# A change to a kernel

A Trainium2 kernel in Tile. Each change is traced through the code before it is run; then its result is given, and at the end why.

## The inputs

From the reference program:

~~~python
D_MODEL = 1024
BATCH = 1
SEQ = 256
DEPTH = 2
GRID_W = 64
CTX_LEN = 256
HEAD_DIM = 64
HGRN_HEADS = 4
HGRN_DK = 64
HGRN_DV = 64
HGRN_CHUNK = 64
HGRN_QK = HGRN_HEADS * HGRN_DK
HGRN_W = HGRN_HEADS * HGRN_DV
LB_MIN = 1e-6
NA_HEADS = 4
NA_WIN_ROWS = 8
NA_WIN_COLS = 16
NA_KEY_COLS = 2 * NA_WIN_COLS
NA_W = NA_HEADS * HEAD_DIM
SWA_Q_HEADS = 8
SWA_KV_HEADS = 2
SWA_GROUP = SWA_Q_HEADS // SWA_KV_HEADS
SWA_WINDOW = 128
SWA_BLOCK = 128
SWA_W = SWA_Q_HEADS * HEAD_DIM
SWA_KV_W = SWA_KV_HEADS * HEAD_DIM
ROPE_BASE = 10000.0
MIX_W = HGRN_W + NA_W + SWA_W
IN_W = 3 * HGRN_QK + 2 * HGRN_W + 3 * NA_W + SWA_W + 2 * SWA_KV_W
N_EXPERTS = 16
N_GROUPS = 4
TOP_K = 2
D_EXPERT = 512
LN_EPS = 1e-5
RMS_EPS = 1e-6
NEG = -1e30
kernel_name = 'hybrid_hgrn2_natten_swa_moe_dit'
F32 = jnp.float32
_drawn_inputs = setup_inputs
def setup_inputs(seed: int = 0) -> dict:
    key = jax.random.key(seed)
    ks = jax.random.split(key, 21)
    nrm = jax.random.normal
    beta = (8.0 * DEPTH) ** -0.25
    d = D_MODEL
    return {
        'x': nrm(ks[0], (BATCH, SEQ, d), F32),
        'c': nrm(ks[1], (BATCH, d), F32),
        'ctx': nrm(ks[2], (BATCH, CTX_LEN, d), F32),
        'c_ctx': nrm(ks[3], (d,), F32),
        'w_ada': nrm(ks[4], (DEPTH, d, 6 * d), F32) * (0.5 * d ** -0.5),
        'b_ada': nrm(ks[5], (DEPTH, 6 * d), F32) * 0.02,
        'w_in': nrm(ks[6], (DEPTH, d, IN_W), F32) * d ** -0.5,
        'lb_logits': nrm(ks[7], (DEPTH, 2, HGRN_QK), F32),
        'hgrn_norm': 1.0 + 0.1 * nrm(ks[8], (DEPTH, HGRN_DV), F32),
        'na_rpb': 0.02 * nrm(ks[9], (DEPTH, NA_HEADS, 2 * NA_WIN_ROWS - 1, 2 * NA_WIN_COLS - 1), F32),
        'swa_sink': nrm(ks[10], (DEPTH, SWA_Q_HEADS), F32),
        'w_out': nrm(ks[11], (DEPTH, MIX_W, d), F32) * (MIX_W ** -0.5 * beta),
        'ln1_g': 1.0 + 0.1 * nrm(ks[12], (DEPTH, d), F32),
        'ln1_b': 0.02 * nrm(ks[13], (DEPTH, d), F32),
        'ln2_g': 1.0 + 0.1 * nrm(ks[14], (DEPTH, d), F32),
        'ln2_b': 0.02 * nrm(ks[15], (DEPTH, d), F32),
        'w_router': nrm(ks[16], (d, N_EXPERTS), F32) * d ** -0.5,
        'router_bias': 0.01 * nrm(ks[17], (N_EXPERTS,), F32),
        'w_gate': nrm(ks[18], (DEPTH, N_EXPERTS, d, D_EXPERT), F32) * d ** -0.5,
        'w_up': nrm(ks[19], (DEPTH, N_EXPERTS, d, D_EXPERT), F32) * d ** -0.5,
        'w_down': nrm(ks[20], (DEPTH, N_EXPERTS, D_EXPERT, d), F32) * (D_EXPERT ** -0.5 * beta),
    }
def setup_inputs(seed=0):
    import zlib
    import numpy as np
    out = dict(_drawn_inputs(seed))
    spreads = {}
    factors = {'ctx': 4.136,
     'b_ada': 3.148,
     'lb_logits': 3.161,
     'hgrn_norm': 5.998,
     'na_rpb': 200.0,
     'swa_sink': 8.0,
     'router_bias': 2.704}
    for name, (base, spread) in spreads.items():
        noise = np.random.default_rng([zlib.crc32(name.encode()), seed]).standard_normal(out[name].shape)
        drawn = base * np.exp(spread * noise) if base else spread * noise
        out[name] = __import__('jax').numpy.asarray(drawn.astype(out[name].dtype))
    for name, factor in factors.items():
        out[name] = (out[name] * factor).astype(out[name].dtype)
    return out
~~~

## The kernel

This version passes the check below. Parts that the changes do not touch are left out, as marked.

~~~python
from contextlib import ExitStack
import numpy as np
import concourse.bass as bass
import concourse.tile as tile
from concourse import mybir
F32 = mybir.dt.float32
F32R = mybir.dt.float32r
BF16 = mybir.dt.bfloat16
I32 = mybir.dt.int32
U32 = mybir.dt.uint32
U8 = mybir.dt.uint8
AF = mybir.ActivationFunctionType
OP = mybir.AluOpType
AX = mybir.AxisListType
P = 128
D = 1024
KB = 8
NX = 256
NT = 512
DEPTH = 2
NE = 16
POOL_EVERY = 8
FE = 512
ALPHA = (2.0 * DEPTH) ** 0.25
LN_EPS = 1e-5
RMS_EPS = 1e-6
LB_MIN = 1e-6
NEG = -1e30
HUGE = 3.0e38
BIG = 1024.0
CAPS = (128, 96)
C_ID, C_BLK, C_ROT = 0, 128, 256
C_COS, C_SIN = 384, 640
C_SWA = 896
C_IOTA = 1920
C_PIDX = 2048
C_LT = 2049
C_W = 2065
T_TRI, T_MSK, T_W = 0, 128, 128 + 7 * 128
K = 256
PIECE = 8 * K
G_X, G_B, G_C, G_D, G_E = 0, 16 * K, 32 * K, 48 * K, 96 * K
N_E = 4
G_W = G_E + N_E * PIECE
def _constants():
    c = np.zeros((P, C_W), np.float32)
    i = np.arange(P)
    c[:, C_ID:C_ID + P] = np.eye(P)
    c[:, C_BLK:C_BLK + P] = (i[:, None] // 64 == i[None, :] // 64) / 64.0
    rot = np.zeros((P, P), np.float32)
    for m in range(P):
        if m % 32 < 16:
            rot[m + 16, m] = -1.0
        else:
            rot[m - 16, m] = 1.0
    c[:, C_ROT:C_ROT + P] = rot
    inv = (np.float32(10000.0) ** (-np.arange(16, dtype=np.float32) / np.float32(16))).astype(np.float32)
    t = np.arange(NX)
    pos = np.where((i % 64 < 32)[:, None], (t // 64)[None, :], (t % 64)[None, :]).astype(np.float32)
    ang = pos * inv[i % 16][:, None]
    c[:, C_COS:C_COS + NX] = np.cos(ang)
    c[:, C_SIN:C_SIN + NX] = np.sin(ang)
    for qb in range(2):
        q = qb * P + i
        k = np.arange(NX)
        c[:, C_SWA + qb * 512:C_SWA + qb * 512 + NX] = np.where(
            np.abs(q[:, None] - k[None, :]) <= 128, 0.0, NEG)
    c[:, C_IOTA:C_IOTA + P] = i[None, :] + 1
    c[:, C_PIDX] = i
    c[:, C_LT:C_LT + 16] = (np.arange(4)[None, :] < np.arange(4)[:, None]).reshape(1, 16)
    w = np.zeros((P, T_W), np.float32)
    w[:, T_TRI:T_TRI + P] = i[:, None] < i[None, :]
    m = w[:, T_MSK:].reshape(P, 7, P)
    s, t = i[:, None], i[None, :]
    for n, b in enumerate((8, 16, 32, 64)):
        m[:, n] = (s // (2 * b) == t // (2 * b)) & (s // b != t // b)
    m[:, 4] = (s // 8 == t // 8) & (s <= t)
    m[:, 5] = (s // 8 == t // 8) & (s > t)
    m[:, 6] = s == t
    w[:, T_MSK:] = m.reshape(P, 7 * P)
    return c, w
COLS = ["nk0", "nq0", "nv0", "nk1", "nq1", "nv1", "af0", "ab0", "aq0", "ai0", "ag0", "sk", "sv", "sq0", "sq1",
        "sq2", "sq3", "af1", "ab1", "aq1", "ai1", "ag1"]
def _columns():
    base = {"aq": 0, "af": 256, "ab": 512, "ai": 768, "ag": 1024, "nq": 1280, "nk": 1536, "nv": 1792}
    a = lambda lo, n: list(range(lo, lo + n))
    out = []
    for c in COLS:
        if c == "sk":
            out += a(2560, 128)
        elif c == "sv":
            out += a(2688, 128)
        elif c[:2] == "sq":
            j = int(c[2])
            out += a(2048 + 64 * j, 64) + a(2048 + 64 * (j + 4), 64)
        else:
            out += a(base[c[:2]] + 128 * int(c[2]), 128)
    return out
def _layout(inp):
    g = {k: np.asarray(v) for k, v in inp.items()}
    o = {}
    o["xc"] = np.concatenate([g["x"][0], g["ctx"][0]], axis=0)
    o["cc"] = np.stack([g["c"][0], g["c_ctx"]], axis=-1).reshape(P, KB * 2)
    w = g["w_ada"].reshape(DEPTH, P, KB, 6, P, 2, 4)
    o["w_ada"] = w.transpose(0, 3, 5, 1, 2, 6, 4).reshape(DEPTH, 12, P, KB * 512)
    o["b_ada"] = g["b_ada"].reshape(DEPTH, 6, P, KB).transpose(2, 0, 1, 3).reshape(P, DEPTH * 6 * KB)
    w = g["w_in"][:, :, _columns()].reshape(DEPTH, P, KB, 11, 2, P)
    o["w_in"] = w.transpose(0, 3, 1, 4, 2, 5).reshape(DEPTH, 11, P, PIECE)
    rows = list(range(512))
    for j in range(4):
        rows += list(range(512 + 64 * j, 576 + 64 * j)) + list(range(512 + 64 * (j + 4), 576 + 64 * (j + 4)))
    w = g["w_out"][:, rows, :].reshape(DEPTH, 4, 2, P, D)
    o["w_out"] = w.transpose(0, 1, 3, 2, 4).reshape(DEPTH, 4, P, PIECE)
    lnv = np.stack([g["ln1_g"], g["ln1_b"], g["ln2_g"], g["ln2_b"]], axis=1)
    o["lnr"] = lnv.reshape(DEPTH * 4, D)
    o["lnv"] = lnv.reshape(DEPTH, 4, P, KB).transpose(2, 0, 1, 3).reshape(P, DEPTH * 4 * KB)
    o["lbl"] = g["lb_logits"].reshape(DEPTH, 2, 2, P).transpose(3, 0, 1, 2).reshape(P, DEPTH * 4)
    o["hnorm"] = np.concatenate([g["hgrn_norm"], g["hgrn_norm"]], axis=1).T
    o["sink"] = np.broadcast_to(g["swa_sink"].reshape(1, DEPTH * 8), (P, DEPTH * 8))
    o["w_router"] = g["w_router"].reshape(P, KB * NE)
    o["rbias"] = np.broadcast_to(g["router_bias"].reshape(1, NE), (P, NE))
    rpb = g["na_rpb"]
    q = np.arange(NX)
    qr, qc = q // 64, q % 64
    cs = np.clip(qc - 8, 0, 48)
    dr = np.clip(qr[None, :] - qr[:, None] + 7, 0, 14)
    dc = np.clip(qc[None, :] - qc[:, None] + 15, 0, 30)
    inside = (qc[None, :] >= cs[:, None]) & (qc[None, :] < cs[:, None] + 16)
    b = np.where(inside[None, None], rpb[:, :, dr, dc], np.float32(NEG))
    o["nabias"] = b.reshape(DEPTH, 4, 2, P, NX).transpose(0, 3, 2, 1, 4).reshape(DEPTH, P, 8 * NX)
    for n in ("w_gate", "w_up"):
        o[n] = g[n].reshape(DEPTH * NE, P, KB * FE)
    o["w_down"] = g["w_down"].reshape(DEPTH * NE, P, 4 * D)
    o["consts"], o["consts2"] = _constants()
    return {k: np.ascontiguousarray(v) for k, v in o.items()}
class _Builder:
    def __init__(self, tc, ap, out, dbg=None, caps=CAPS):
        self.tc, self.nc, self.ap, self.out, self.dbg, self.caps = tc, tc.nc, ap, out, dbg or {}, caps
    def dump(self, name, t):
        if name in self.dbg:
            self.nc.sync.dma_start(self.dbg[name], t)
    def run(self):
        tc = self.tc
        with ExitStack() as ctx:
            pool = lambda name, bufs, **k: ctx.enter_context(tc.tile_pool(name=name, bufs=bufs, **k))
            self.cp = pool("const", 1)
            self.sp = pool("scratch", 2)
            self.ps = pool("ps", 8, space=bass.MemoryType.PSUM)
            self.dp = pool("dram", 1, space=bass.MemoryType.DRAM)
            self.G = self.cp.tile([P, G_W], F32, name="G")
            self.GR = self.cp.tile([P, 48 * K], F32R, name="GR")
            full = lambda o, n: self.G[:, o:o + KB * n].rearrange("p (k t) -> p k t", k=KB)
            self.x = full(G_X, NT)
            self.ys = [full(G_X, NT), full(G_X + 8 * K, NX)]
            self.xt = [self.g(G_X + tb * D, D) for tb in range(4)]
            v = lambda o: self.GR[:, o:o + 16 * K].rearrange("p (k t) -> p k t", k=KB)
            self.Fh, self.Fl = v(0), v(16 * K)
            self.lastw = None
            self.nsp = self.ne = self.nsub = self.pool_every = 0
            self.setup()
            for l in range(DEPTH):
                self.h2d = self.dp.tile([NX if l else NT, D], F32, name=f"h2d{l}")
                self.mixer(l)
                self.moe(l)
    def g(self, off, n):
        return self.G[:, off:off + n]
    def bank(self, name):
        return self.ps.tile([P, 512], F32, tag="bank", name=name)
    def st(self, name, n, dt=F32, bufs=2):
        return self.sp.tile([P, n], dt, tag=name, name=name, bufs=bufs)
    def spiece(self, src):
        t = self.g(G_E + (self.ne % N_E) * PIECE, PIECE)
        self.ne += 1
        self.late(self.nc.sync.dma_start(t, src))
        return t
    def late(self, ld):
        if self.lastw:
            self.tc.add_manual_dep(ld.ins, self.lastw.ins.name, mybir.DependencyInfo(
                mybir.DependencyClass.NoSync, mybir.DependencyReason.DATA), reason="behind the last expert")
    def split(self, raw):
        n = raw.shape[1]
        u = n // 512
        base, m = self.srange
        if self.nsp % m + u > m:
            self.nsp += m - self.nsp % m
        o = base + (self.nsp % m) * 1024
        self.nsp += u
        hi, lo = self.GR[:, o:o + n], self.GR[:, o + n:o + 2 * n]
        self.nc.scalar.copy(hi, raw)
        self.nsub += 1
        eng = self.nc.gpsimd if self.pool_every and self.nsub % self.pool_every == 0 else self.nc.vector
        eng.tensor_sub(lo, raw, hi.bitcast(F32))
        return hi, lo
    def setup(self):
        nc, ap, cp = self.nc, self.ap, self.cp
        small = {"cc": KB * 2, "b_ada": DEPTH * 48, "lnv": DEPTH * 32, "lbl": DEPTH * 4, "hnorm": DEPTH,
                 "sink": DEPTH * 8, "w_router": KB * NE, "rbias": NE}
        self.s = {k: cp.tile([P, n], F32, name="s_" + k) for k, n in small.items()}
        con = self.con = cp.tile([P, C_W], F32, name="con")
        self.ident = con[:, C_ID:C_ID + P]
        nc.scalar.dma_start(self.s["cc"], ap["cc"])
        nc.scalar.dma_start(con[:, 0:P], ap["consts"][:, 0:P])
        nc.scalar.dma_start(self.s["b_ada"], ap["b_ada"])
        self.sT = cp.tile([P, KB, 32], F32, name="sT")
        nc.vector.memset(self.sT, 0.0)
        cc = self.s["cc"].rearrange("p (k s) -> p k s", s=2)
        nc.scalar.activation(self.sT[:, :, 0:2], cc, AF.Sigmoid)
        nc.vector.tensor_mul(self.sT[:, :, 0:2], self.sT[:, :, 0:2], cc)
        self.mod = [cp.tile([P, 6, KB, 2], F32, name=f"mod{i}") for i in range(DEPTH)]
        aw = [self.g(o, 2 * PIECE) for o in (G_D, G_D + 2 * PIECE, G_D + 4 * PIECE, G_B)]
        xin = [self.g(G_C + 4 * K * i, D) for i in range(4)]
        load = lambda n, s, h: nc.sync.dma_start(aw[n], ap["w_ada"][0, 2 * s + h])
        load(0, 1, 0)
        for tb in range(4):
            nc.sync.dma_start(xin[tb], ap["xc"][tb * P:(tb + 1) * P, :])
        load(1, 0, 0)
        self.first = [self.spiece(ap["w_in"][0, i]) for i in (0, 1)]
        load(2, 1, 1)
        self.first.append(self.spiece(ap["w_in"][0, 2]))
        load(3, 0, 1)
        nc.sync.dma_start(con[:, P:], ap["consts"][:, P:])
        for k in small:
            if k not in ("cc", "b_ada"):
                nc.sync.dma_start(self.s[k], ap[k])
        self.ada(0, 1, 0, aw[0])
        for tb in range(4):
            xv = xin[tb].rearrange("t (p k) -> t k p", k=KB)
            for h in range(2):
                pb = self.bank(f"xtp{tb}{h}")
                for k in range(4):
                    nc.tensor.transpose(pb[:, k * P:(k + 1) * P], xv[:, h * 4 + k, :], self.ident)
                src = pb.rearrange("p (k t) -> p k t", k=4)
                dst = self.x[:, h * 4:h * 4 + 4, tb * P:(tb + 1) * P]
                if h:
                    nc.scalar.copy(dst, src)
                else:
                    nc.vector.tensor_copy(dst, src)
        self.ada(0, 0, 0, aw[1])
        self.aw = aw
    def setup2(self):
        nc, ap, cp, con = self.nc, self.ap, self.cp, self.con
        c2 = self.g(G_B + 3 * D, T_W)
        nc.scalar.dma_start(c2, ap["consts2"])
        self.tri = cp.tile([P, P], BF16, name="tri")
        nc.vector.tensor_copy(self.tri, c2[:, T_TRI:T_TRI + P])
        mk = cp.tile([P, 7, P], U8, name="masks")
        nc.vector.tensor_copy(mk, c2[:, T_MSK:].rearrange("p (a b) -> p a b", a=7))
        self.mask = mk
        self.Sd = cp.tile([P, 512], F32, name="Sd")
        nc.gpsimd.memset(self.Sd, 0.0)
        self.lt = cp.tile([P, 4, 4], BF16, name="lt")
        nc.vector.tensor_copy(self.lt, con[:, C_LT:C_LT + 16].rearrange("p (i j) -> p i j", i=4))
        self.one = cp.tile([P, P], BF16, name="one")
        nc.vector.memset(self.one, 1.0)
        self.eps = cp.tile([P, 1], F32, name="eps")
        nc.vector.memset(self.eps, RMS_EPS)
        self.nsink = cp.tile([P, DEPTH * 8], F32, name="nsink")
        nc.vector.tensor_scalar_mul(self.nsink, self.s["sink"], -1.0)
        lb = self.s["lbl"]
        t = cp.tile([P, 4, 4], F32, name="lbt")
        self.lb = cp.tile([P, DEPTH, 4], F32, name="lb")
        self.lb1m = cp.tile([P, DEPTH, 4], F32, name="lb1m")
        nc.vector.tensor_max(t[:, 0], lb[:, 0:4], lb[:, 4:8])
        nc.vector.tensor_sub(t[:, 1], lb[:, 0:4], t[:, 0])
        nc.vector.tensor_sub(t[:, 2], lb[:, 4:8], t[:, 0])
        nc.scalar.activation(t[:, 1:3], t[:, 1:3], AF.Exp)
        nc.vector.tensor_add(t[:, 3], t[:, 1], t[:, 2])
        nc.vector.reciprocal(t[:, 3], t[:, 3])
        nc.vector.tensor_mul(t[:, 1], t[:, 1], t[:, 3])
        nc.vector.tensor_mul(t[:, 2], t[:, 2], t[:, 3])
        nc.vector.tensor_sub(self.lb[:, 0], t[:, 1], t[:, 1])
        nc.vector.tensor_add(t[:, 2], t[:, 2], t[:, 1])
        nc.vector.tensor_sub(self.lb[:, 1], t[:, 2], t[:, 1])
        nc.vector.tensor_scalar_max(self.lb, self.lb, LB_MIN)
        nc.vector.tensor_scalar(self.lb1m, self.lb, -1.0, 1.0, op0=OP.mult, op1=OP.add)
    def ada(self, l, s, hf, w=None):
        nc = self.nc
        if w is None:
            src = self.ap["w_ada"][l, 2 * s + hf]
            w = [self.spiece(src[:, i * PIECE:(i + 1) * PIECE]) for i in range(2)]
        else:
            w = [w[:, 0:PIECE], w[:, PIECE:2 * PIECE]]
        pb = self.bank("ada")
        for kb in range(KB):
            g = 32 * (kb % 4)
            nc.tensor.matmul(pb[g:g + 32, :], self.sT[:, kb, :], w[kb // 4][:, (kb % 4) * 512:(kb % 4 + 1) * 512],
                             start=kb < 4, stop=kb >= 4, tile_position=(0, g))
        ev = self.st("vt", 512)
        nc.scalar.copy(ev, pb)
        pt = self.bank("adaT")
        for k in range(4):
            nc.tensor.transpose(pt[:, k * P:(k + 1) * P], ev[:, k * P:(k + 1) * P], self.ident)
        red = self.st("adar", 8).rearrange("p (k s) -> p k s", s=2)
        nc.vector.tensor_reduce(red, pt.rearrange("p (k g s) -> p k s g", k=4, g=4)[:, :, 0:2, :], axis=AX.X,
                                op=OP.add)
        o = (l * 6 + s) * KB + 4 * hf
        b = self.s["b_ada"][:, o:o + 4]
        nc.vector.tensor_tensor(self.mod[l][:, s, 4 * hf:4 * hf + 4], red, b[:, :, None].to_broadcast([P, 4, 2]),
                                op=OP.add)
    def block(self, pb, w, kbs, t, first, last):
        hi, lo = w
        for n, kb in enumerate(kbs):
            c = slice(n * P, (n + 1) * P)
            for i, (a, m) in enumerate(((hi, self.Fh), (hi, self.Fl), (lo, self.Fh))):
                self.nc.tensor.matmul(pb[:, t], a[:, c], m[:, kb, t], start=first and n == 0 and i == 0,
                                      stop=last and n == len(kbs) - 1 and i == 2)
    def ncols(self, c):
        return self.nq if c[:2] in ("aq", "ag", "nq", "sq") else NT
    def start0(self):
        nc = self.nc
        cols = COLS[:6]
        sc = self.st("sc1", 16).rearrange("p (k s) -> p k s", s=2)
        pbs = {}
        post = None
        for part in range(2):
            ks = range(4 * part, 4 * part + 4)
            nc.vector.tensor_scalar_add(sc[:, ks[0]:ks[-1] + 1], self.mod[0][:, 1, ks[0]:ks[-1] + 1], 1.0)
            for kb in ks:
                h = self.st("tmp", 512)
                for c in range(2):
                    t = slice(c * NX, c * NX + NX)
                    nc.vector.tensor_scalar(h[:, t], self.x[:, kb, t], sc[:, kb, c:c + 1],
                                            self.mod[0][:, 0, kb, c:c + 1], op0=OP.mult, op1=OP.add)
                nc.scalar.copy(self.Fh[:, kb], h)
                nc.vector.tensor_sub(self.Fl[:, kb], h, self.Fh[:, kb].bitcast(F32))
            for i, c in enumerate(cols):
                if not part:
                    pbs[c] = self.bank(c)
                o = (i % 2) * 1024 + 512 * part
                self.block(pbs[c], self.split(self.first[i // 2][:, o:o + 512]), ks, slice(0, NT), part == 0, part == 1)
                if part:
                    nxt = self.evict(0, c, pbs[c])
                    if post:
                        post()
                    post = nxt
                elif i in (1, 4):
                    s = int(i == 1)
                    self.ada(0, s, 1, self.aw[3 - s])
        post()
        self.setup2()
    def start1(self):
        self.first = []
        cols = COLS[:6]
        post = None
        for g in (0, 2, 4):
            for i in range(g, g + 2):
                if i % 2 == 0:
                    self.first.append(self.spiece(self.ap["w_in"][1, i // 2]))
            ws = [self.split(self.first[i // 2][:, (i % 2) * 1024:(i % 2 + 1) * 1024]) for i in range(g, g + 2)]
            pbs = [self.bank(c) for c in cols[g:g + 2]]
            for h in range(2):
                for i in range(2):
                    c = cols[g + i]
                    if h and self.ncols(c) == NX:
                        continue
                    self.block(pbs[i], ws[i], range(KB), slice(h * NX, (h + 1) * NX), True, True)
            for i in range(2):
                nxt = self.evict(1, cols[g + i], pbs[i])
                if post:
                    post()
                post = nxt
        post()
    def proj(self, l, cols, fills=0):
        post = None
        for c in cols:
            i = COLS.index(c)
            if i % 2 == 0:
                self.wi = self.spiece(self.ap["w_in"][l, i // 2])
            pb = self.bank(c)
            w = self.split(self.wi[:, (i % 2) * 1024:(i % 2 + 1) * 1024])
            self.block(pb, w, range(KB), slice(0, self.ncols(c)), True, True)
            nxt = self.evict(l, c, pb)
            if post:
                post()
            post = nxt
            yield
            if i % 2 and fills:
                fills -= 1
                self.fill()
        if post:
            post()
    def fill(self, n=1):
        for _ in range(n):
            if self.adas:
                a = self.adas.pop(0)
                self.ada(*a)
                if a[1:] == (5, 1):
                    self.vectors(a[0])
    def mixer(self, l):
        self.srange, self.nsp = (32 * K, 4), 0
        nc, ap = self.nc, self.ap
        last = l == DEPTH - 1
        nq = self.nq = NX if last else NT
        B, C, Dg = G_B, G_C, G_D
        self.qn = [self.g(B + b * 512, 512) for b in range(2)]
        self.kn = [self.g(B + 1024 + b * 512, 512) for b in range(2)]
        self.vn = self.g(B + 2048, 1024).rearrange("p (t c) -> p t c", t=4)
        self.ks = self.g(B + 3072, 512)
        self.vs = self.g(B + 3584, 512).rearrange("p (t c) -> p t c", t=4)
        self.qs = [self.g(C + j * 512, 512) for j in range(4)]
        self.nb = self.g(C + 2048, 2048).rearrange("p (a k) -> p a k", a=8)
        self.hv = self.g(Dg + 24 * K, 1024).rearrange("p (t c) -> p t c", t=4)
        self.y = self.ys[l]
        self.wi = None
        self.direct = False
        self.npp = self.npt = 0
        self.late(nc.sync.dma_start(self.nb.rearrange("p a k -> p (a k)"), ap["nabias"][l]))
        self.adas = [(l, s, h) for s in (2, 4, 3, 5) for h in range(2)]
        if l == 0:
            self.adas += [(1, s, h) for s in (1, 0) for h in range(2)]
        def args(j):
            if j < 2:
                return (self.qn[j], self.kn[j],
                        lambda hh, k: self.vn[:, k, j * P + 64 * hh:j * P + 64 * hh + 64], 2 + j, None)
            o = l * 8 + j - 2
            return (self.qs[j - 2], self.ks, lambda hh, k: self.vs[:, k, 64 * hh:64 * hh + 64], 2 + j,
                    [self.nsink[:, o:o + 1], self.nsink[:, o + 4:o + 5]])
        def ux(*js):
            for j in js:
                yield from self.heads_x(*args(j), na=j if j < 2 else None)
        def uc(*js):
            for j in js:
                if not last:
                    yield from self.heads_c(*args(j))
        def fills(n):
            for _ in range(n):
                self.fill()
                yield
        def weave(*gs):
            live = list(gs)
            while live:
                for p in list(live):
                    for _ in range(p[1]):
                        if p in live and next(p[0], StopIteration) is StopIteration:
                            live.remove(p)
        pj = lambda a, b, n=0: self.proj(l, COLS[a:b], n)
        if l == 0:
            self.start0()
        else:
            self.start1()
        weave((pj(6, 12, 3), 1), (ux(0, 1), 2))
        weave((self.hgrn(l, 0), 2), (pj(12, 16, 2), 1), (uc(0, 1), 1))
        weave((pj(16, 22, 2), 1), (ux(2, 3), 2))
# ... lines 444 to 464 left out
    def ysplit(self, b, c):
        t = slice(c * NX, (c + 1) * NX)
        self.nc.scalar.copy(self.Fh[:, b, t], self.y[:, b, t])
        self.nc.vector.tensor_sub(self.Fl[:, b, t], self.y[:, b, t], self.Fh[:, b, t].bitcast(F32))
    def out_y(self, py, yb, c):
        t = slice(c * NX, (c + 1) * NX)
        if self.direct:
            self.nc.scalar.copy(self.Fh[:, yb, t], py[:, :NX])
            self.nc.vector.tensor_sub(self.Fl[:, yb, t], py[:, :NX], self.Fh[:, yb, t].bitcast(F32))
        else:
            self.nc.scalar.copy(self.y[:, yb, t], py[:, :NX])
    def vectors(self, l):
# ... lines 477 to 490 left out
        self.wA = self.sp.tile([P, 2, KB, NE], F32, tag="wA", name="wA", bufs=1)
# ... lines 492 to 499 left out
        self.vd = self.dp.tile([8, D], F32, name=f"vd{l}")
        nc.scalar.dma_start(self.vd[:, :].rearrange("r (p k) -> p r k", k=KB),
                            md.rearrange("p r c k -> p (r c) k"))
    def vload(self, dst, row):
        self.late(self.nc.sync.dma_start(dst, row.to_broadcast([P, D])))
        return dst
    def xres(self, c):
        for tb in range(2 * c, 2 * c + 2):
            self.nc.sync.dma_start(self.xt[tb], self.ap["xc"][tb * P:(tb + 1) * P, :])
    def vecs(self, l):
        vd, lnr = self.vd, self.ap["lnr"]
        rows = [("g1", 0, vd[0:1, :]), ("A2", 0, vd[2:3, :]), ("B2", 0, vd[4:5, :]), ("g1", 1, vd[1:2, :]),
                ("l1g", 0, lnr[4 * l:4 * l + 1, :]), ("l1b", 0, lnr[4 * l + 1:4 * l + 2, :]),
                ("A2", 1, vd[3:4, :]), ("B2", 1, vd[5:6, :])]
        self.V = {}
        for i, (n, c, r) in enumerate(rows):
            if i == 4:
                yield
            if l == 0 or c == 0:
                self.V[n, c] = self.vload(self.g((G_D if i < 4 else G_C) + i % 4 * D, D), r)
    def outproj(self, l, c):
        nc = self.nc
# ... lines 522 to 524 left out
        def mm(n, tb, w):
            kb = order[n]
            t = slice(c * NX + tb * P, c * NX + tb * P + P)
            for h in range(2):
                m = slice(h * 512, (h + 1) * 512)
                for i, (a, b) in enumerate(((self.Fh, w[0]), (self.Fl, w[0]), (self.Fh, w[1]))):
                    nc.tensor.matmul(pbs[tb][h], a[:, kb, t], b[:, m], start=n == 0 and i == 0,
                                     stop=n == KB - 1 and i == 2)
# ... lines 533 to 559 left out
    def normed(self, z, sm, junk):
        nc = self.nc
        nmu, vs = self.st("nmu", 1, bufs=4), self.st("vs", 1, bufs=4)
        nc.vector.tensor_scalar_mul(nmu, sm, -1.0 / D)
        nc.scalar.activation(junk, z, AF.Square, bias=nmu, accum_out=vs)
        rstd = self.rsqrt(vs)
        nc.vector.tensor_scalar(z, z, nmu, rstd, op0=OP.add, op1=OP.mult)
    def ln1(self, l, c):
# ... lines 568 to 571 left out
        for tb in range(2):
            g = 2 * c + tb
            z, h2 = self.g(G_B + g * D, D), self.g(G_D + (4 + tb) * D, D)
            for h in range(2):
                m = slice(h * 512, (h + 1) * 512)
# ... lines 577 to 582 left out
            if g == self.nq // P - 1:
                nc.scalar.activation(self.st("sg", 1), z[:, 0:1], AF.Sigmoid)
            hT = self.g(G_D + (6 + tb) * D, D)
            zv = z.rearrange("t (p k) -> t k p", k=KB)
            for h in range(2):
# ... lines 588 to 599 left out
            tt(h2, h2, V["B2", c], op=OP.add)
            nc.sync.dma_start(self.h2d[g * P:(g + 1) * P, :], h2)
            nc.gpsimd.tensor_mul(self.xt[g], z, V["l1g", 0])
            nc.gpsimd.tensor_add(self.xt[g], self.xt[g], V["l1b", 0])
            yield
    def evict(self, l, c, pb):
        nc = self.nc
        n = self.ncols(c)
        if c[0] == "a":
            b = int(c[2])
            arr = lambda k: self.g(G_D + k * 512, 512)
            d = {"af": 0, "ab": 1}.get(c[:2])
            if d is not None:
# ... lines 613 to 641 left out
    def vtrans(self, pb, dst):
        nc = self.nc
        t = self.st("vt", 512)
        nc.scalar.copy(t, pb)
        def post():
            pt = self.bank("vT")
            for tb in range(4):
                nc.tensor.transpose(pt[:, tb * P:(tb + 1) * P], t[:, tb * P:(tb + 1) * P], self.ident)
            nc.scalar.copy(dst, pt.rearrange("t (b c) -> t b c", b=4))
        return post
    def rope(self, v):
        nc, con = self.nc, self.con
        pr = self.bank("rot")
        nc.tensor.matmul(pr[:, :NX], con[:, C_ROT:C_ROT + P], v, start=True, stop=True)
        t = self.st("tmp", 512)[:, :NX]
        nc.vector.tensor_tensor(t, pr[:, :NX], con[:, C_SIN:C_SIN + NX], op=OP.mult)
        nc.vector.tensor_tensor(v, v, con[:, C_COS:C_COS + NX], op=OP.mult)
        nc.vector.tensor_add(v, v, t)
    def hgrn(self, l, b):
        nc, nq = self.nc, self.nq
        arr = lambda k: self.g(G_D + k * 512, 512)
        I, J, k0, k1, q, sg, X, E = (arr(i) for i in range(8))
        kk = (k0, k1)
        lv = [self.g(G_D + 16 * K + i * 512, 512) for i in range(4)]
        tt = nc.vector.tensor_tensor
        flat = lambda t, c, n: t[:, :n].rearrange("p (n h c) -> p n h c", h=2, c=c)
# ... lines 668 to 672 left out
        S = self.g(G_D + 28 * K, 1024)
        nc.gpsimd.memset(S, 0.0)
        S = [S[:, g * 512:g * 512 + nq] for g in range(2)]
# ... lines 676 to 678 left out
        def grow(c):
            n = NT // (2 * c)
            mul = lambda o, v: tt(o, o, v.to_broadcast([P, n, c]), op=OP.mult)
            mul(lo(X, c), up(I, c)[:, :, c - 1:c])
            mul(up(I, c), lo(I, c)[:, :, c - 1:c])
            mul(up(E, c), lo(J, c)[:, :, 0:1])
            mul(lo(J, c), up(J, c)[:, :, 0:1])
        def lev(kt, qt):
            pbs = [self.bank("lev") for g in range(2)]
            for c in range(nch):
                for g in range(2):
                    nc.tensor.matmul(pbs[g][:, cs[c]], kt[rows[g], cs[c]], qt[rows[g], cs[c]], start=True, stop=True)
            return pbs
        def put(dst, m, pb):
            nc.vector.copy_predicated(ch(dst), self.mask[:, m, None, :].to_broadcast([P, nch, P]), ch(pb[:, :nq]))
# ... lines 694 to 731 left out
        V = lambda c, g: self.hv[:, c, b * P + 64 * g:b * P + 64 * g + 64]
        order = ([2, 3, 0, 1], [3, 2, 1, 0])
        st = {}
        for d in range(2):
# ... lines 736 to 748 left out
            for n in (1, 2):
                c = order[d][n]
                F = I[:, c * P + P - 1:c * P + P] if d == 0 else J[:, c * P:c * P + 1]
# ... lines 752 to 776 left out
    def softmax_end(self, nm, ls, sinks):
        nc = self.nc
        if sinks:
            es = self.st("es", 4)
            for hh in range(2):
                nc.vector.tensor_scalar(es[:, 2 * hh:2 * hh + 2], nm[:, 2 * hh:2 * hh + 2], sinks[hh], None,
                                        op0=OP.subtract)
            nc.scalar.activation(es, es, AF.Exp)
            nc.vector.tensor_add(ls, ls, es)
        nc.vector.reciprocal(ls, ls)
    def ptile(self):
        self.npp += 1
        return self.g(G_D + 32 * K + (self.npp % 4) * 512, 512)
    def pttile(self):
        self.npt += 1
        return self.g(G_D + 40 * K + (self.npt % 2) * 1024, 1024).rearrange("p (k q) -> p k q", k=4)
    def heads_x(self, qT, kT, V, yb, sinks, na):
        nc, con = self.nc, self.con
# ... lines 795 to 817 left out
        PT = [self.pttile() for hh in range(2)]
# ... lines 819 to 827 left out
        py = self.bank("py")
# ... lines 829 to 834 left out
    def heads_c(self, qT, kT, V, yb, sinks):
# ... lines 836 to 858 left out
        PT = self.pttile()
# ... lines 860 to 869 left out
        py = self.bank("pyc")
# ... lines 871 to 876 left out
    def fold(self, lnv, v, sc, sh, tag):
        nc = self.nc
        A, Bv = (self.st(tag + x, 16).rearrange("p (k s) -> p k s", s=2) for x in "ab")
        bc = lambda u: u[:, :, None].to_broadcast([P, KB, 2])
        nc.vector.tensor_scalar_add(A, sc, 1.0)
        nc.vector.tensor_tensor(Bv, A, bc(lnv[:, v + 1]), op=OP.mult)
        nc.vector.tensor_add(Bv, Bv, sh)
        nc.vector.tensor_tensor(A, A, bc(lnv[:, v]), op=OP.mult)
        return A, Bv
    def moe(self, l):
        nc, ap = self.nc, self.ap
        last = l == DEPTH - 1
        T = NX if last else NT
        Yd = self.dp.tile([2 * T, D], F32, name=f"Yd{l}")
# ... lines 891 to 898 left out
        R = self.rall
        g2 = [self.vload(self.g(R[6] + c * D, D), self.vd[6 + c:7 + c, :]) for c in range(T // NX)]
        ys = [R[4], R[5], G_B, G_B + 2 * D]
        for g in range(T // P):
            for j in range(2):
                ld = nc.sync.dma_start(self.g(ys[g] + j * D, D), Yd[j * T + g * P:j * T + (g + 1) * P, :])
                for o in self.scat:
                    self.tc.add_manual_dep(ld.ins, o.ins.name, mybir.DependencyInfo(
# ... lines 907 to 912 left out
        for c in range(T // NX):
            zs = []
            for tb in range(2):
# ... lines 916 to 926 left out
                if last:
                    o = y[1]
                    for eng, m in ((nc.vector, slice(0, 704)), (nc.gpsimd, slice(704, D))):
                        eng.tensor_mul(o[:, m], y[0][:, m], l2[0][:, m])
                        eng.tensor_add(o[:, m], o[:, m], l2[1][:, m])
                    nc.sync.dma_start(self.out[tb * P:(tb + 1) * P, :], o)
            if last:
                continue
# ... lines 935 to 954 left out
    def route(self, l, T):
        nc, con = self.nc, self.con
        B = T // P
        pb = self.lg
        top = [G_B + 10 * K]
        def t(shape):
            n = int(np.prod(shape))
            v = self.g(top[0], n)
            top[0] += n
            assert top[0] <= G_B + 16 * K
            if len(shape) == 1:
                return v
            names = "abc"[:len(shape)]
            return v.rearrange(f"p ({' '.join(names)}) -> p {' '.join(names)}", **dict(zip(names, shape)))
# ... lines 969 to 975 left out
        V = t([B * 5, 4])
# ... lines 977 to 985 left out
        gt, eq = (self.sp.tile([P, m, 4, 4], BF16, tag="cmp", name="cmp", bufs=2) for _ in range(2))
# ... lines 987 to 997 left out
        chb = self.sp.tile([P, B, NE], BF16, tag="chb", name="chb", bufs=1)
# ... lines 999 to 1011 left out
        meta = self.sp.tile([P, 4, NE, 3], BF16, tag="meta", name="meta", bufs=1)
# ... lines 1013 to 1017 left out
        self.idx = self.sp.tile([P, 2, NE], U32, tag="idx", name="idx", bufs=1)
# ... lines 1019 to 1037 left out
        self.cnt = self.sp.tile([P, 1], I32, tag="cnt", name="cnt", bufs=1)
        nc.vector.tensor_copy(self.cnt, cm)
    def slots(self, l, T, experts, r, idx, eng=None):
        nc, con = self.nc, self.con
        B = T // P
# ... lines 1043 to 1060 left out
    def buf(self, i):
        return self.g(self.bufs[i], D)
    def gather(self, i, h2d, ig, T, cap):
        nc = self.nc
        hg = self.buf(i % self.NH)
        nc.gpsimd.indirect_dma_start(out=hg[:cap], out_offset=None, in_=h2d[:, :],
                                     in_offset=bass.IndirectOffsetOnAxis(ap=ig, axis=0),
                                     bounds_check=T - 1, oob_is_err=False)
        return hg
# ... lines 1070 to 1102 left out
    def htrans(self, i, a):
        nc = self.nc
        o = 16 * K + (i % 2) * 4 * K
        hi, lo = self.GR[:, o:o + 512], self.GR[:, o + 512:o + 1024]
        pb = self.bank("hT")
        av = a.rearrange("t (p k) -> t k p", k=4)
        for k in range(4):
            nc.tensor.transpose(pb[:, k * P:(k + 1) * P], av[:, k, :], self.ident)
        nc.scalar.copy(hi, pb)
        nc.vector.tensor_sub(lo, pb, hi.bitcast(F32))
        return hi, lo
# ... lines 1114 to 1133 left out
    def wload(self, l, e, names):
        out = []
        for n in names:
            for i in range(2):
                t = self.g(self.ring[self.nr % len(self.ring)], PIECE)
                self.nr += 1
                eng = self.nc.gpsimd if 9 < self.nr <= 12 else self.nc.sync
                self.lastw = eng.dma_start(t, self.ap[n][l * NE + e][:, i * PIECE:(i + 1) * PIECE])
                out.append(t)
        return out
    def experts(self, l, h2d, Yd, T):
        cap = self.caps[l]
        self.ring = ([G_E + (self.ne + i) % N_E * PIECE for i in range(N_E)] + [G_D + i * PIECE for i in (4, 5, 0, 1)] +
                     [G_C + PIECE, G_D + 2 * PIECE, G_D + 3 * PIECE, G_C])
        self.rall = list(self.ring)
        self.bufs = [G_B + i * D for i in range(4)]
        if l:
            self.bufs += [G_X + 2 * D, G_X + 3 * D]
# ... lines 1152 to 1181 left out
    def overflow(self, l, h2d, Yd, T):
        nc, tc, ap = self.nc, self.tc, self.ap
        cap = self.caps[l]
        R = -(-T // cap)
        cnt = nc.values_load(self.cnt[0:1, 0:1], min_val=0, max_val=T)
        with tc.If(cnt > cap):
            tab = self.dp.tile([2 * (R - 1) * NE, P], U32, name=f"tab{l}")
            idx = self.sp.tile([P, 2, NE], U32, tag="idxo", name="idxo", bufs=1)
            ii = self.sp.tile([P, 2], U32, tag="ii", name="ii", bufs=1)
            for r in range(1, R):
                self.slots(l, T, range(NE), r, idx)
                for i in range(2):
                    n = (2 * (r - 1) + i) * NE
                    nc.sync.dma_start(tab[n:n + NE, :cap].rearrange("e p -> p e"), idx[:cap, i])
            w = [self.g(self.ring[i], PIECE) for i in range(6)]
            for r in range(1, R):
                with tc.For_i(0, NE) as e:
                    for m, n in enumerate(("w_gate", "w_up", "w_down")):
                        src = ap[n][bass.ds(l * NE + e, 1)].rearrange("o p c -> p (o c)")
                        for i in range(2):
                            nc.sync.dma_start(w[2 * m + i], src[:, i * PIECE:(i + 1) * PIECE])
                    for i in range(2):
                        nc.sync.dma_start(ii[:cap, i:i + 1], tab[bass.ds((2 * (r - 1) + i) * NE + e, 1), :cap]
                                          .rearrange("o p -> p o"))
                    hg = self.gather(0, h2d, ii[:cap, 0:1], T, cap)
                    a = self.gateup(0, self.hload(0, hg, cap), w[0:4])
                    self.down(None, self.htrans(0, a), w[4:6], Yd, ii[:cap, 1:2], T, cap)
def _build(nc, shapes, out_shape, dbg=None, caps=CAPS):
    aps = {}
    for k, (s, dt) in shapes.items():
        aps[k] = nc.dram_tensor(f"in_{k}_dram", s, mybir.dt.from_np(dt), kind="ExternalInput").ap()
    out = nc.dram_tensor("out_0_dram", out_shape, F32, kind="ExternalOutput").ap()
    d = {k: nc.dram_tensor(k, s, F32, kind="ExternalOutput").ap() for k, s in (dbg or {}).items()}
    with tile.TileContext(nc, schedule_with_timeline_sim=False) as tc:
        _Builder(tc, aps, out, d, caps).run()
def kernel(**inputs):
    import concourse.bacc as bacc
    from concourse.bass_utils import run_bass_kernel_spmd
    arrs = _layout(inputs)
    nc = bacc.Bacc("TRN2", target_bir_lowering=False, num_devices=1)
    _build(nc, {k: (v.shape, v.dtype) for k, v in arrs.items()}, (NX, D))
    r = run_bass_kernel_spmd(nc, [{f"in_{k}_dram": v for k, v in arrs.items()}], core_ids=[0])
    return r.results[0]["out_0_dram"].reshape(1, NX, D)
~~~

## The check

Each version is built for the chip and then run in the instruction-level simulator with its race detector on. The run must end, and the outputs must be finite and agree with the reference within bounds. A version can fail by a data race, a semaphore race, a deadlock, NaN or inf, wrong values, a read of memory that it has not written, or a refusal by the build. The simulator fills memory that was never written with NaN and refuses most reads of bytes that still belong to an earlier tile. Tile gives a tile its slot at its first write; tiles of one tag take their slots in the order in which the code first writes them, while other ready work may be reordered; a deadlock over slots is found when the kernel is built.

## Change 1, to the kernel above

~~~diff
--- before.py
+++ after.py
@@ -219,6 +219,7 @@
         self.first.append(self.spiece(ap["w_in"][0, 2]))
         load(3, 0, 1)
         nc.sync.dma_start(con[:, P:], ap["consts"][:, P:])
+        nc.sync.dma_start(self.g(G_D, T_W), ap["consts2"])
         for k in small:
             if k not in ("cc", "b_ada"):
                 nc.sync.dma_start(self.s[k], ap[k])
@@ -239,8 +240,7 @@
         self.aw = aw
     def setup2(self):
         nc, ap, cp, con = self.nc, self.ap, self.cp, self.con
-        c2 = self.g(G_B + 3 * D, T_W)
-        nc.scalar.dma_start(c2, ap["consts2"])
+        c2 = self.g(G_D, T_W)
         self.tri = cp.tile([P, P], BF16, name="tri")
         nc.vector.tensor_copy(self.tri, c2[:, T_TRI:T_TRI + P])
         mk = cp.tile([P, 7, P], U8, name="masks")
~~~

### Trace

1. Hunk 1, in `setup`: adds `nc.sync.dma_start(self.g(G_D, T_W), ap["consts2"])` on the sync queue, after the `con[:, P:]` load and before the small loads. Hunk 2, in `setup2`: removes the scalar-queue load of `consts2` into `self.g(G_B + 3 * D, T_W)`, and aliases `c2` to `self.g(G_D, T_W)`. Buffer touched: tile `G`. No PSUM bank, pool tag or hand-written semaphore changes.

2. Shapes. `T_W = 128 + 7 * 128 = 1024`; `K = 256`; `PIECE = 2048`; `G_D = 48 * 256 = 12288`. The new write covers G columns 12288 to 13311, on 128 partitions, F32. `consts2` is `[P, T_W]`, so both sides match, and an HBM to SBUF load from sync is legal. It needs no cast. No allocation grows, so no space sum is needed.

3. Who else uses those columns in `setup`? `aw = [self.g(o, 2 * PIECE) for o in (G_D, G_D + 2 * PIECE, G_D + 4 * PIECE, G_B)]`. So `aw[0]` is columns 12288 to 16383, `aw[1]` 16384 to 20479, `aw[2]` 20480 to 24575, and `aw[3]` starts at 4096. The new write overlays the first 1024 columns of `aw[0]` and nothing of the other three.

4. Is `aw[0]` already consumed when the new line is traced? `load(0, 1, 0)` writes it from `w_ada[0, 2]` as the first sync load. Its only reader is `self.ada(0, 1, 0, aw[0])`, and that call stands after the small-load loop, hence after the new DMA. The traced order on columns 12288 to 13311 is: write w_ada, write consts2, read by matmul.

5. Does anything allow the matmul to take the older bytes? Tile derives RAW and WAW edges from access history in code order. The consts2 DMA waits for the w_ada DMA (WAW), and the matmuls wait for both. Although the Trainium skill's DMA page says that two DMAs on one queue are not ordered by the queue, the overlapping writes receive a completion wait here. So no race arises, and the final contents are fixed: consts2 in the first 1024 columns.

6. `ada` by hand with `w = [w[:, 0:PIECE], w[:, PIECE:2 * PIECE]]`. kb=0 reads `w[0][:, 0:512]`, which is consts2 columns 0 to 511 (the triangle and three masks). kb=1 reads `w[0][:, 512:1024]`, the remaining four masks. kb=2 reads 1024 to 1535, genuine w_ada. kb=7 reads `w[1][:, 1536:2048]`, genuine. Two of eight contraction blocks use wrong weights.

7. How large is the error? Genuine weights have scale `0.5 * d ** -0.5`, about 0.016. The replacements are 0 or 1, with up to 127 ones in a triangle column. A dot with silu of c over tens of partitions gives errors of order several, against a genuine modulation of order 0.3. All products stay finite.

8. Where does it go? `self.mod[0][:, 1, 0:4]` receives it. `start0` forms `sc = mod + 1` for kb 0 to 3 and computes `h = x * sc + shift`, then Fh and Fl. Every layer 0 projection contracts over those four of eight blocks. No later line in the printed code rebuilds this entry: the `adas` list for layer 0 holds s in (2, 4, 3, 5).

9. Could the enlarged values become NaN or inf first? The h values grow by roughly one order. The softmax and HGRN interiors are left out in part, so they cannot be followed to the end; the printed `softmax_end` and sigmoid style gates give no overflow at this size.

10. Does c2 still hold the masks at `setup2`? In `start0` the inner ada calls use `aw[2]` and `aw[1]`, which do not touch 12288 to 13311. The n-columns' destinations `qn`, `kn`, `vn` lie from G_B; the `evict` lines are left out in part. The named layout leaves c2 intact, and later HGRN writes to `G_D + k * 512` come after the vector copies and get a WAR wait. This use closes.

11. The old location: removing the write at `G_B + 3 * D` (7168 to 8191) only removes a user, and `c2` has no other reader. That closes too.

12. Weighing: the overwrite of `aw[0]` before `self.ada(0, 1, 0, aw[0])` occurs on every schedule, since dependencies enforce it. All memory read was written, everything is ordered, and the values are finite. The forecast is a build and run that end, with outputs far from the reference; overflow to NaN is a smaller possibility.

Verdict before the run: it gives wrong values (chance of passing: 2 in 100).

### Result

The version produced NaN or inf.

~~~text
NonfiniteError: lev_891 has 77 nonfinite elements, 0.11749267578125%
~~~

## Trying a fix

Step 4 found it: consts2 overwrites part of aw[0] before its ada call. The 77 nonfinite elements, 0.11749267578125 percent of a 128 by 512 bank, arise in lev_891, a bank from lev in hgrn; likely step 8's bad modulation overflows there, the possibility that step 9 played down.

~~~diff
--- before.py
+++ after.py
@@ -220,9 +220,9 @@
         load(3, 0, 1)
         nc.sync.dma_start(con[:, P:], ap["consts"][:, P:])
-        nc.sync.dma_start(self.g(G_D, T_W), ap["consts2"])
         for k in small:
             if k not in ("cc", "b_ada"):
                 nc.sync.dma_start(self.s[k], ap[k])
         self.ada(0, 1, 0, aw[0])
+        nc.sync.dma_start(self.g(G_D, T_W), ap["consts2"])
         for tb in range(4):
             xv = xin[tb].rearrange("t (p k) -> t k p", k=KB)
~~~

Now the matmuls on aw[0] precede the consts2 write in code order, so the write waits for them and the modulation is right. The load stays in setup, on sync, and c2 stays at G_D. Nothing printed writes columns 12288 to 13311 before setup2. The wait needs no later sync load, so no cycle forms. The left-out evict lines are the remaining risk, a small one. Chance of passing: 94 in 100.

The patched version passed the check.

The pass confirms that the order against `aw[0]`'s reader was the fault; the overflow path stays a guess at left-out lines, and nothing was run on a chip. The patch cures it, giving up only the load's freedom to start before that `ada` call. "Nothing printed writes columns 12288 to 13311 before setup2" is false: `load(0, 1, 0)` does, but before the `ada` call.

## Why change 1 failed

The deciding rule comes from the code and from how Tile orders accesses: a write traced before a reader of the same bytes replaces what that reader takes, and one traced after it waits. Before the change, `setup2` loaded `consts2` at `G_B + 3 * D`, inside `aw[3]`, after the last `ada` call that reads `aw[3]`. A chip run in the failing order would use the same wrong weights (not run).

The trace in hindsight. The cause was reached in steps 4 to 8; the failure class went wrong in step 9. It said that h grows "by roughly one order" and that the printed gates "give no overflow at this size", although the HGRN gate arithmetic had not been followed.

Step 7 fed this with "errors of order several". The mean of silu over a normal input is about 0.2, so a triangle column with up to 127 ones sums to about 26, and the 64-wide mask adds about 13: tens, against a genuine 0.3. The printed code also gave warning of range trouble: `nc.vector.tensor_sub(self.lb[:, 0], t[:, 1], t[:, 1])` makes the layer 0 bound zero before `LB_MIN = 1e-6` is applied. `hgrn` multiplies along chunks in `grow`, and eight factors near 1e-6 give 1e-48, below F32 range. That this is the path to the nonfinite values is likely, not shown: the deciding `evict` and `hgrn` lines are left out. Step 12 stated that "the values are finite", which the run refutes, and ranked NaN as the smaller possibility without this arithmetic.

Step 10 also names a wrong buffer: `self.ada(0, s, 1, self.aw[3 - s])` takes `aw[2]` at i = 1 and `aw[3]` at i = 4, not `aw[1]`, which `setup` had already used. `aw[3]` is columns 4096 to 8191, so the conclusion that these calls leave 12288 to 13311 alone stands, and the patched version, which still keeps `c2` there, passed. The ordering in steps 4 and 5, the column ranges in steps 2 and 3 and the kb counts in step 6 hold.

To carry over. When a load is moved into a buffer that is reused, check that it stands after the last reader of the old contents in code order. If it does not, estimate the size of the wrong values and carry it into long products such as gate decays before choosing between wrong values and NaN.
